# A change to a kernel

A Trainium2 kernel in Tile. Each change is traced through the code before it is run; then its result is given, and at the end why.

## The inputs

From the reference program:

~~~python
D_MODEL = 1024
BATCH = 1
SEQ = 1024
DEPTH = 1
N_META = 16
EPS = 1e-6
ATT_HEADS = 8
ATT_KV_HEADS = 2
ATT_GROUP = ATT_HEADS // ATT_KV_HEADS
HEAD_DIM = 64
WINDOW = 128
ATT_BLOCK = 128
ROPE_THETA = 10000.0
GLA_HEADS = 4
GLA_DK = 256
GLA_DV = 512
GLA_DK_HEAD = GLA_DK // GLA_HEADS
GLA_DV_HEAD = GLA_DV // GLA_HEADS
GLA_RANK = 16
GLA_TAU = 16.0
GLA_CHUNK = 16
D_FF = 2816
CONV_WIDTH = 3
ATT_Q = ATT_HEADS * HEAD_DIM
ATT_KV = ATT_KV_HEADS * HEAD_DIM
SPLIT_SIZES = (ATT_Q, ATT_KV, ATT_KV, GLA_DK, GLA_DK, GLA_DV, GLA_DV, GLA_RANK, D_MODEL, D_MODEL)
SPLIT_POINTS = tuple(int(s) for s in np.cumsum(SPLIT_SIZES)[:-1])
D_IN = int(sum(SPLIT_SIZES))
kernel_name = "hybrid_swa_sink_gla_convglu_block"
_first_inputs = setup_inputs
_narrow_inputs = setup_inputs
~~~

The reference program's inputs, by name, type and shape:

~~~text
x: float32 [1, 1024, 1024]
meta_tokens: float32 [16, 1024]
mix_norm: float32 [1, 1024]
w_in: float32 [1, 1024, 4368]
b_in: float32 [1, 4368]
w_alpha: float32 [1, 16, 256]
b_alpha: float32 [1, 256]
attn_sinks: float32 [1, 8]
gla_head_norm: float32 [1, 128]
w_proj_attn: float32 [1, 512, 1024]
w_proj_gla: float32 [1, 512, 1024]
w_out: float32 [1, 1024, 1024]
ffn_norm: float32 [1, 1024]
w_up: float32 [1, 1024, 5632]
conv_w: float32 [1, 3, 2816]
conv_b: float32 [1, 2816]
w_down: float32 [1, 2816, 1024]
final_norm: float32 [1024]
~~~

## The kernel

This version passes the check below.

~~~python
from contextlib import ExitStack
import concourse.bass as bass
import concourse.tile as tile
from concourse import mybir
from concourse.masks import make_identity
from concourse._compat import with_exitstack
F32 = mybir.dt.float32
F32R = mybir.dt.float32r
U8 = mybir.dt.uint8
I32 = mybir.dt.int32
AF = mybir.ActivationFunctionType
ALU = mybir.AluOpType
AX = mybir.AxisListType
PSUM = bass.MemoryType.PSUM
P = 128
D = 1024
KT = D // P
T = 1040
NM = 16
QS = 14
NQ = T - QS
NFF = 22
FF = 2816
EPS = 1e-6
NEG = -1.0e30
DECAY_MAX = 64.0
LAG = 2
PRB = (1, 1, 1, 1)
LEAD = 0
NPOS = 4
MA, MB = 2, 1
SPAN = 37
ATT = (1, 0, 2, 3, 4, 5, 6, 7, 8)
CF = 512
POOL_X = ()
CL = 8
AQ, AK, AV, GQ, GK, GV, GR, GL, GA, GB = 0, 512, 640, 768, 1024, 1280, 1792, 2304, 2320, 3344
TILES = [(0, NM)] + [(NM + P * i, P) for i in range(8)]
CH_ALL = [(0, 272), (272, 384), (656, 384)]
CH_Q = [(14, 258), (272, 384), (656, 384)]
CH_E = [(14, 342), (356, 342), (698, 342)]
CH_V = [(16, 340), (356, 342), (698, 342)]
LEVELS = (64, 32, 16, 8, 4, 2)
@with_exitstack
def hybrid_block(ctx, tc, x, meta, mix_norm, w_in, b_in, w_alpha, b_alpha, sinks, ghn,
                 w_pa, w_pg, w_out, ffn_norm, w_up, conv_w, conv_b, w_down, fnorm,
                 rope_c, rope_s, masks, out):
    nc = tc.nc
    pe, act, dve, pool, sp = nc.tensor, nc.scalar, nc.vector, nc.gpsimd, nc.sync
    x = x[0]
    w_in, w_up, w_down, w_out = w_in[0], w_up[0], w_down[0], w_out[0]
    w_pa, w_pg, w_alpha = w_pa[0], w_pg[0], w_alpha[0]
    out = out[0]
    def f32(ap):
        return ap.bitcast(F32)
    cp = ctx.enter_context(tc.tile_pool(name="cp", bufs=1))
    big = ctx.enter_context(tc.tile_pool(name="big", bufs=1))
    wp = ctx.enter_context(tc.tile_pool(name="wp", bufs=2))
    dp = ctx.enter_context(tc.tile_pool(name="dp", bufs=1, space=bass.MemoryType.DRAM))
    ps = ctx.enter_context(tc.tile_pool(name="ps", bufs=1, space=PSUM))
    PB = {"mm": 3, "s": 2, "pt": 1, "pv": 2}
    def bank(tag, name):
        return ps.tile([P, 512], F32, tag=tag, bufs=PB[tag], name=name)
    def split(st, hi, lo):
        act.copy(hi, st)
        dve.tensor_tensor(lo, st, f32(hi), ALU.subtract)
    def strip(parts, nk, name):
        st = wp.tile([P, KT, P], F32, tag="wst", name=f"st_{name}")
        hi = wp.tile([P, KT, P], F32R, tag="whi", name=f"hi_{name}")
        lo = wp.tile([P, KT, P], F32R, tag="wlo", name=f"lo_{name}")
        for d, s in parts(st):
            sp.dma_start(d, s)
        split(st[:, :nk], hi[:, :nk], lo[:, :nk])
        return hi, lo
    def cols(w, c0, nk):
        return lambda st: [(st[:, :nk], w[:, c0:c0 + P].rearrange("(k p) n -> p k n", p=P))]
    def dense(wt, rh, rl, nk, n, name):
        hi, lo = wt
        o = bank("mm", f"d_{name}")
        for k in range(nk):
            pe.matmul(o[:, :n], hi[:, k, :], rh(k), start=(k == 0), stop=False)
            pe.matmul(o[:, :n], hi[:, k, :], rl(k), start=False, stop=False)
            pe.matmul(o[:, :n], lo[:, k, :], rh(k), start=False, stop=(k == nk - 1))
        return o
    def rsqrt_act(dst, ms, tmp):
        act.activation(tmp, ms, AF.Sqrt, bias=eps_c[:ms.shape[0]], scale=1.0)
        dve.reciprocal(dst, tmp)
    def rsqrt_newton(y, x, t, ti):
        dve.tensor_scalar(x, x, EPS, None, ALU.add)
        dve.tensor_scalar(ti, x.bitcast(I32), 1, None, ALU.logical_shift_right)
        dve.tensor_scalar(y.bitcast(I32), ti, -1.0, 1597463007.0, ALU.mult, ALU.add)
        for _ in range(3):
            dve.tensor_tensor(t, y, y, ALU.mult)
            dve.scalar_tensor_tensor(t, t, -0.5, x, ALU.mult, ALU.mult)
            dve.scalar_tensor_tensor(y, t, 1.5, y, ALU.add, ALU.mult)
    eps_c = cp.tile([P, 1], F32, name="eps_c")
    pool.memset(eps_c, EPS)
    warm = cp.tile([P, 1], F32, name="warm")
    act.activation(warm, eps_c, AF.Sqrt)
    ident = cp.tile([P, P], F32, name="ident")
    make_identity(nc, ident)
    uh = big.tile([P, KT, T], F32R, tag="A", name="uh")
    ul = big.tile([P, KT, T], F32R, tag="B", name="ul")
    xs = [big.tile([P, 4, D], F32, tag=t, name=f"xs{t}") for t in ("C1", "C2")]
    keep = tc.alloc_tile_pool(name="keep", bufs=1)
    ks_ = [[keep.tile([P, T], F32R, name=f"ks{kv}{z}") for z in range(2)] for kv in range(2)]
    vs_ = [keep.tile([P, 10, P], F32R, name=f"vs{kv}") for kv in range(2)]
    gq = keep.tile([P, 2, T], F32, name="gq")
    gk = keep.tile([P, 2, T], F32, name="gk")
    ebl = keep.tile([P, 9, 2], F32, name="ebl")
    at0 = keep.tile([NM, 4, NM], F32, name="at0")
    y0 = keep.tile([P, 4, 2], F32, name="y0")
    gate_d = dp.tile([20 * P, NQ], F32, name="gate_d")
    gv_d = dp.tile([T, 512], F32, name="gv_d")
    early = tc.alloc_tile_pool(name="early", bufs=1)
    gbc = early.tile([P, D], F32, name="gbc")
    crow = early.tile([P, P], F32, name="crow")
    ccol = cp.tile([P, P], F32, name="ccol")
    bcol = ccol[:, 0:32]
    fcol = ccol[:, 32:40]
    cwb = ccol[:, 40:128].rearrange("p (t f) -> p t f", t=4)
    def const_load():
        rows = [(0, 4, 0, b_in[0, AQ:AQ + 256].rearrange("(j p) -> j p", p=64)),
                (0, 4, 64, b_in[0, AQ + 256:AQ + 512].rearrange("(j p) -> j p", p=64)),
                (4, 5, 0, b_in[0, AK:AK + P].rearrange("(j p) -> j p", p=P)),
                (5, 9, 0, b_in[0, GQ:GQ + 512].rearrange("(j p) -> j p", p=P)),
                (9, 13, 0, b_in[0, GR:GR + 512].rearrange("(j p) -> j p", p=P)),
                (13, 29, 0, b_in[0, GA:GA + 2048].rearrange("(j p) -> j p", p=P)),
                (29, 31, 0, b_alpha[0].rearrange("(j p) -> j p", p=P)),
                (31, 32, 0, ghn[0].rearrange("(j p) -> j p", p=P)),
                (32, 40, 0, ffn_norm[0].rearrange("(j p) -> j p", p=P)),
                (40, 106, 0, conv_w[0].rearrange("t (f p) -> (t f) p", p=P)),
                (106, 128, 0, conv_b[0].rearrange("(f p) -> f p", p=P))]
        for a, b, c, v in rows:
            sp.dma_start(crow[a:b, c:c + v.shape[1]], v)
    def const_turn():
        tp = bank("pt", "ctp")
        pe.transpose(tp[:, :P], crow, ident)
        dve.tensor_copy(ccol, tp[:, :P])
    mkf = cp.tile([P, P], F32, name="mkf")
    mkn = cp.tile([P, P], F32, name="mkn")
    mkt = early.tile([P, P], F32, name="mkt")
    mk = cp.tile([P, P], U8, name="mk")
    mu = cp.tile([P, P], U8, name="mu")
    m0f = early.tile([2, NM], F32, name="m0f")
    m0 = cp.tile([2, NM], U8, name="m0")
    ones_m = cp.tile([P, P], F32, name="ones_m")
    ones_r = cp.tile([P, 1], F32, name="ones_r")
    def mask_make():
        pool.memset(ones_m, 1.0 / D)
        pool.memset(ones_r, 1.0)
        for t, sh, cm, st, base in ((mkf, [P, P], -1, 1, 0), (mkt, [P, P], 1, -1, 0), (m0f, [2, NM], 1, -1, QS)):
            pool.memset(t, 1.0)
            pool.affine_select(out=t, in_=t, compare_op=ALU.is_ge, fill=0.0, base=base,
                               pattern=[[st, sh[1]]], channel_multiplier=cm)
        pool.tensor_scalar(mkn, mkf, -1.0, 1.0, ALU.mult, ALU.add)
        pool.tensor_copy(mk, mkt)
        pool.tensor_copy(mu, mkf)
        pool.tensor_copy(m0, m0f)
    def x_load(i):
        t0, n = TILES[i]
        sp.dma_start(xs[(i % 8) // 4][:n, i % 4], meta if i == 0 else x[t0 - NM:t0 - NM + n])
    junk = early.tile([P, D], F32, name="junk")
    def x_norm(i):
        t0, n = TILES[i]
        xt = xs[(i % 8) // 4][:n, i % 4]
        ss = early.tile([P, 3], F32, tag="ss", bufs=4, name=f"ss{i}")
        act.activation(junk[:n], xt, AF.Square, scale=1.0 / 32.0, accum_out=ss[:n, 0:1])
        rsqrt_act(ss[:n, 2:3], ss[:n, 0:1], ss[:n, 1:2])
        if i in POOL_X:
            pool.tensor_tensor(xt, xt, gbc[:n], ALU.mult)
            dve.tensor_scalar(xt, xt, ss[:n, 2:3], None, ALU.mult)
        else:
            dve.scalar_tensor_tensor(xt, xt, ss[:n, 2:3], gbc[:n], ALU.mult, ALU.mult)
    def x_turn(i):
        t0, n = TILES[i]
        xt = xs[(i % 8) // 4][:n, i % 4]
        for h in range(2):
            tp = bank("s" if h else "pv", f"tp{i}_{h}")
            for k in range(4):
                pe.transpose(tp[:, k * P:k * P + n], xt[:, (h * 4 + k) * P:(h * 4 + k + 1) * P],
                             ident[:n, :n])
            tv = tp.rearrange("p (k n) -> p k n", k=4)[:, :, :n]
            hv = uh[:, h * 4:h * 4 + 4, t0:t0 + n]
            act.copy(hv, tv)
            dve.tensor_tensor(ul[:, h * 4:h * 4 + 4, t0:t0 + n], tv, f32(hv), ALU.subtract)
    def ur(t, c0, n):
        return lambda k: t[:, k, c0:c0 + n]
    def qparts(j):
        def f(st):
            return [(st[:, :, hf * 64:hf * 64 + 64],
                     w_in[:, AQ + (j + 4 * hf) * 64:AQ + (j + 4 * hf) * 64 + 64].rearrange(
                         "(k p) n -> p k n", p=P)) for hf in range(2)]
        return f
    def pparts(i):
        def f(st):
            return [(st[hf * 64:hf * 64 + 64, 0:4],
                     w_pa[hf * 256:hf * 256 + 256, i * P:i * P + P].rearrange("(j p) n -> p j n", p=64))
                    for hf in range(2)] + \
                   [(st[:, 4:8], w_pg[:, i * P:i * P + P].rearrange("(k p) n -> p k n", p=P))]
        return f
    def gplan(a, b):
        return [(f"g{g}", cols(w_in, (GR + g * P) if g < 4 else (GA + (g - 4) * P), KT), KT) for g in range(a, b)]
    plan = [("q4", cols(w_in, AK, KT), KT)] + [(f"q{j}", qparts(j), KT) for j in range(4)]
    plan += [(f"gk{s}", cols(w_in, GK + s * P, KT), KT) for s in range(2)]
    plan += gplan(0, 4)
    plan += [(f"gq{s}", cols(w_in, GQ + s * P, KT), KT) for s in range(2)]
    plan += gplan(4, 20)
    plan += [(f"p{i}", pparts(i), KT) for i in range(KT)]
    for z in range(2):
        plan += [(f"wo{i}_{z}", cols(w_out, i * P, KT), KT) for i in range(KT)]
    for f in range(NFF):
        plan += [(f"ua{f}", cols(w_up, f * P, KT), KT), (f"uv{f}", cols(w_up, FF + f * P, KT), KT)]
    ready = []
    def fetch(m=2):
        while len(ready) < m and plan:
            nm, parts, nk = plan.pop(0)
            ready.append((nm, strip(parts, nk, nm)))
    def take(name):
        fetch(1 if name == "q4" else 2)
        nm, wt = ready.pop(0)
        assert nm == name, (nm, name)
        return wt
    def run(name, chunks, consume, between=lambda c0: None):
        wt = take(name)
        for c0, n in chunks:
            between(c0)
            consume(dense(wt, ur(uh, c0, n), ur(ul, c0, n), KT, n, f"{name}_{c0}"), c0, n)
    mask_make()
    x_load(0)
    x_load(1)
    act.dma_start(gbc, mix_norm[0].partition_broadcast(P))
    x_load(2)
    x_norm(0)
    x_norm(1)
    x_turn(0)
    x_norm(2)
    x_turn(1)
    fetch(1)
    for i in (3, 4, 5, 6, 7, 8):
        x_load(i)
        if i == CL:
            const_load()
    x_norm(3)
    x_turn(2)
    x_norm(4)
    cs = early.tile([P, T], F32, name="cs")
    sn = early.tile([P, T], F32, name="sn")
    c1 = None
    def x_more(c0):
        if c0 == 0:
            const_turn()
            x_norm(5)
            x_turn(3)
        elif c0 == 272:
            x_norm(6)
            x_turn(4)
            x_norm(7)
            x_turn(5)
            fetch(1)
        else:
            x_norm(8)
            for i in (6, 7, 8):
                x_turn(i)
            for b in range(4):
                sp.dma_start(cs[b * 32:b * 32 + 32], rope_c)
                sp.dma_start(sn[b * 32:b * 32 + 32], rope_s[(b % 2) * 32:(b % 2) * 32 + 32])
    for j in (4, 0, 1, 2, 3):
        isk = j == 4
        o0 = 0 if isk else QS
        rt = early.tile([P, T], F32, tag="rt", bufs=2, name=f"rt{j}")
        rs = early.tile([P, T], F32, tag="rs", bufs=1, name=f"rs{j}")
        run(f"q{j}", CH_ALL if isk else CH_Q,
            lambda o, c0, n: act.activation(rt[:, c0:c0 + n], o[:, :n], AF.Identity,
                                            bias=bcol[:, j:j + 1], scale=1.0),
            x_more if isk else lambda c0: None)
        if isk:
            c1 = big.tile([P, 4, NQ], F32, tag="C1", name="c1")
        for b in range(4):
            act.dma_start(rs[b * 32:b * 32 + 32, o0:], rt[(b ^ 1) * 32:(b ^ 1) * 32 + 32, o0:])
        pool.tensor_tensor(rs[:, o0:], rs[:, o0:], sn[:, o0:], ALU.mult)
        dve.tensor_tensor(rt[:, o0:], rt[:, o0:], cs[:, o0:], ALU.mult)
        if isk:
            dve.tensor_tensor(rt, rt, rs, ALU.add)
            for kv in range(2):
                r, ro = slice(kv * 64, kv * 64 + 64), slice(64 - kv * 64, P - kv * 64)
                kh, kl = ks_[kv]
                act.copy(kh[r], rt[r])
                dve.tensor_tensor(kl[r], rt[r], f32(kh[r]), ALU.subtract)
                act.copy(kh[ro], rt[r])
                pool.tensor_copy(kl[ro], f32(kl[r]))
        else:
            dve.tensor_tensor(c1[:, j, :], rt[:, o0:], rs[:, o0:], ALU.add)
    early.release()
    bgq8 = cp.tile([P, 2], F32, name="bgq8")
    dve.tensor_scalar(bgq8, bcol[:, 5:7], 0.125, None, ALU.mult)
    tm = tc.alloc_tile_pool(name="tm", bufs=1)
    btm = tm.tile([P, 656], F32, name="btm")
    act.dma_start(btm[:, 0:P], b_in[0, AV:AV + P].partition_broadcast(P))
    act.dma_start(btm[:, P:640], b_in[0, GV:GV + 512].partition_broadcast(P))
    act.dma_start(btm[:, 640:656], b_in[0, GL:GL + 16].partition_broadcast(P))
    wal = tm.tile([NM, 256], F32, name="wal")
    act.dma_start(wal, w_alpha)
    glT = tm.tile([NM, T], F32, name="glT")
    vp = tm.tile([P, P], F32, name="vp")
    pool.memset(vp, 0.0)
    def evac_gq(dst, bias, scale, s):
        return lambda o, c0, n: act.activation(dst[:, s, c0:c0 + n], o[:, :n], AF.Identity,
                                               bias=bias, scale=scale)
    def split_v(i, n, src):
        for kv in range(2):
            sv = src[:n, kv * 64:kv * 64 + 64]
            hi = vs_[kv][:n, i, kv * 64:kv * 64 + 64]
            lo = vs_[kv][:n, i, 64 - kv * 64:P - kv * 64]
            act.copy(hi, sv)
            pool.tensor_tensor(lo, sv, f32(hi), ALU.subtract)
    def tm_weights(hf):
        th = tm.tile([P, KT, 328], F32R, tag="th", name=f"th{hf}")
        tl = tm.tile([P, KT, 328], F32R, tag="tl", name=f"tl{hf}")
        for k in range(KT):
            st = tm.tile([P, 328], F32, tag="tst", bufs=2, name=f"tst{hf}_{k}")
            r = slice(k * P, k * P + P)
            if hf == 0:
                sp.dma_start(st[:, 0:P], w_in[r, AV:AV + P])
                sp.dma_start(st[:, P:328], w_in[r, GV:GV + 200])
            else:
                sp.dma_start(st[:, 0:312], w_in[r, GV + 200:GV + 512])
                sp.dma_start(st[:, 312:328], w_in[r, GL:GL + 16])
            split(st, th[:, k, :], tl[:, k, :])
        return th, tl
    def tm_run(hf, th, tl):
        for i, (t0, n) in enumerate(TILES):
            o = bank("mm", f"tm{hf}_{i}")
            for k in range(KT):
                a, b = uh[:, k, t0:t0 + n], ul[:, k, t0:t0 + n]
                pe.matmul(o[:n, :328], a, th[:, k, :], start=(k == 0), stop=False)
                pe.matmul(o[:n, :328], a, tl[:, k, :], start=False, stop=False)
                pe.matmul(o[:n, :328], b, th[:, k, :], start=False, stop=(k == KT - 1))
            tv = tm.tile([P, 328], F32, tag="tv", bufs=2, name=f"tv{hf}_{i}")
            dve.tensor_tensor(tv[:n], o[:n, :328], btm[:n, hf * 328:hf * 328 + 328], ALU.add)
            if hf == 0:
                split_v(i, n, tv)
                sp.dma_start(gv_d[t0:t0 + n, 0:200], tv[:n, P:328])
                if i == 0:
                    act.dma_start(vp[P - NM:], tv[:NM, :P])
            else:
                sp.dma_start(gv_d[t0:t0 + n, 200:512], tv[:n, 0:312])
                gp = bank("s", f"gp{i}")
                pe.transpose(gp[:NM, :n], tv[:n, 312:328], ident[:n, :n])
                act.copy(glT[:, t0:t0 + n], gp[:NM, :n])
    def gate(g, between=lambda c0: None):
        def consume(o, c0, n):
            ev = keep.tile([P, 342], F32, tag="ev", bufs=2, name=f"gev{g}_{c0}")
            act.activation(ev[:, :n], o[:, :n], AF.Silu if g < 4 else AF.Identity,
                           bias=bcol[:, 9 + g:10 + g], scale=1.0)
            sp.dma_start(gate_d[g * P:g * P + P, c0 - QS:c0 - QS + n], ev[:, :n])
        run(f"g{g}", CH_E, consume, between)
    w0 = tm_weights(0)
    run("gk0", CH_ALL, evac_gq(gk, bcol[:, 7:8], 1.0, 0))
    run("gk1", CH_ALL, evac_gq(gk, bcol[:, 8:9], 1.0, 1))
    for g in range(4):
        gate(g)
    run("gq0", CH_ALL, evac_gq(gq, bgq8[:, 0:1], 0.125, 0))
    tm_run(0, *w0)
    split_v(9, P, vp)
    w1 = tm_weights(1)
    run("gq1", CH_ALL, evac_gq(gq, bgq8[:, 1:2], 0.125, 1))
    tm_run(1, *w1)
    tb = tm.tile([P, KT * 328], F32R, tag="th", name="tb")
    tq = tm.tile([P, KT * 328], F32R, tag="tl", name="tq")
    la = f32(tb)[:, :2 * T].rearrange("p (s t) -> p s t", s=2)
    zt = f32(tq)[:, :2 * T].rearrange("p (s t) -> p s t", s=2)
    for s in range(2):
        ba = bcol[:, 29 + s:30 + s]
        for c0, n in CH_ALL:
            o = bank("s", f"z{s}_{c0}")
            pe.matmul(o[:, :n], wal[:, s * P:s * P + P], glT[:, c0:c0 + n], start=True, stop=True)
            dve.tensor_scalar(zt[:, s, c0:c0 + n], o[:, :n], ba, 0.0, ALU.add, ALU.min)
            act.activation(la[:, s, c0:c0 + n], o[:, :n], AF.Abs, bias=ba, scale=1.0)
    act.activation(la, la, AF.Exp, scale=-1.0)
    act.activation(la, la, AF.Ln, bias=1.0, scale=1.0)
    dve.tensor_tensor(la, zt, la, ALU.subtract)
    for s in range(2):
        for t0, n in TILES:
            v = la[:, s, t0:t0 + n]
            dve.tensor_tensor_scan(v, ones_r.broadcast_to([P, n]), v, 0.0, ALU.mult, ALU.add)
    def lasts(s):
        return [la[:, s, NM - 1:NM], la[:, s, NM:].rearrange("p (c n) -> p c n", n=P)[:, :, P - 1]]
    for s in range(2):
        l0, l1 = lasts(s)
        dve.tensor_copy(ebl[:, 0:1, s], l0)
        dve.tensor_copy(ebl[:, 1:9, s], l1)
    lr = tm.tile([P, 9, 2], F32, name="lr")
    dve.tensor_copy(lr, ebl)
    act.activation(ebl, ebl, AF.Exp, scale=1.0 / 16)
    at = big.tile([P, 8, 4, P], F32, tag="C2", name="at")
    pool.memset(at, 0.0)
    pool.memset(at0, 0.0)
    def grams(c, lq, lk):
        t0, n = TILES[c]
        dst = at0 if c == 0 else at[:, c - 1]
        for z in range(2):
            r = slice(z * 64, z * 64 + 64)
            o = bank("pv" if z else "s", f"gm{c}_{z}").rearrange("p (s m) -> p s m", s=4)
            for s in range(2):
                pe.matmul(o[:n, s, :n], lk(r, s), lq(r, s), start=True, stop=True)
            dve.copy_predicated(dst[:n, z * 2:z * 2 + 2, :], mu[:n, :n].unsqueeze(1).broadcast_to([n, 2, n]),
                                o[:n, 0:2, :n])
    def middle(c0, t0, nch, n):
        w = nch * n
        qk = f32(tq)[:, :4 * w].rearrange("p (z s t) -> p z s t", z=2, s=2)
        for s in range(2):
            bv = la[:, s, t0:t0 + w].rearrange("p (c n) -> p c n", n=n)
            dve.tensor_tensor(qk[:, 0, s].rearrange("p (c n) -> p c n", n=n), bv,
                              bv[:, :, n // 2 - 1:n // 2].broadcast_to([P, nch, n]), ALU.subtract)
        act.activation(qk[:, 1], qk[:, 0], AF.Exp, scale=-1.0 / 16)
        act.activation(qk[:, 0], qk[:, 0], AF.Exp, scale=1.0 / 16)
        dve.tensor_tensor(qk[:, 0], qk[:, 0], gq[:, :, t0:t0 + w], ALU.mult)
        pool.tensor_tensor(qk[:, 1], qk[:, 1], gk[:, :, t0:t0 + w], ALU.mult)
        for c in range(nch):
            grams(c0 + c, lambda r, s: qk[r, 0, s, c * n:c * n + n], lambda r, s: qk[r, 1, s, c * n:c * n + n])
    fl = tm.tile([P, 2], F32, name="fl")
    fi = tm.tile([1, 1], I32, name="fi")
    def flag_make():
        dve.tensor_reduce(fl[:, 0:1], lr.rearrange("p a b -> p (a b)"), AX.X, ALU.min)
        fp_ = bank("s", "flag")
        pe.transpose(fp_[:1, :P], fl[:, 0:1], ident)
        dve.tensor_reduce(fl[:1, 1:2], fp_[:1, :P], AX.X, ALU.min)
        dve.tensor_scalar(fi, fl[:1, 1:2], -16.0 * DECAY_MAX, None, ALU.is_lt)
    def mid_a(c0):
        if c0 == CH_E[MA][0]:
            middle(0, 0, 1, NM)
            middle(1, NM, 4, P)
    def mid_b(c0):
        if c0 == CH_E[MB][0]:
            flag_make()
            middle(5, NM + 4 * P, 4, P)
    gate(4)
    gate(5, mid_a)
    gate(6, mid_b)
    def levels(c, lmk):
        t0, n = TILES[c]
        b = la[:, :, t0:t0 + n]
        qc, kc = gq[:, :, t0:t0 + n], gk[:, :, t0:t0 + n]
        dst = at0 if c == 0 else at[:, c - 1]
        pool.memset(dst[:n], 0.0)
        def gram(lhs, qsl, oview, mask_i, m):
            mm = lmk[:n, mask_i * 64:mask_i * 64 + n // 2].rearrange("p (a m) -> p a m", m=m)
            for z in range(2):
                r = slice(z * 64, z * 64 + 64)
                o = bank("s", f"lg{c}_{mask_i}_{z}").rearrange("p (j m) -> p j m", j=4)
                for s in range(2):
                    pe.matmul(o[:n, s, :n // 2], lhs[r, s, :], qsl(r, s), start=True, stop=True)
                for s in range(2):
                    dve.copy_predicated(oview(z * 2 + s), mm,
                                        o[:n, s, :n // 2].rearrange("p (a m) -> p a m", m=m))
        for li, m in enumerate(LEVELS + (1,)):
            if m >= n:
                continue
            nb_ = n // (2 * m)
            e = tm.tile([P, 2, P], F32, tag="lv", bufs=1, name=f"lv{c}_{m}")
            bv = b.rearrange("p s (a m) -> p s a m", m=2 * m)
            ev = e[:, :, :n].rearrange("p s (a m) -> p s a m", m=2 * m)
            kv_ = kc.rearrange("p s (a m) -> p s a m", m=2 * m)
            qv_ = qc.rearrange("p s (a m) -> p s a m", m=2 * m)
            hi = 2 * m if m == 1 else m
            for s in range(2):
                rf = bv[:, s, :, hi - 1:hi].broadcast_to([P, nb_, m])
                pool.tensor_tensor(ev[:, s, :, :m], rf, bv[:, s, :, :m], ALU.subtract)
                pool.tensor_tensor(ev[:, s, :, m:], bv[:, s, :, m:], rf, ALU.subtract)
            act.activation(e[:, :, :n], e[:, :, :n], AF.Exp, scale=1.0 / 16)
            for s in range(2):
                pool.tensor_tensor(ev[:, s, :, :m], ev[:, s, :, :m], kv_[:, s, :, :m], ALU.mult)
                pool.tensor_tensor(ev[:, s, :, m:], ev[:, s, :, m:], (kv_ if m == 1 else qv_)[:, s, :, m:],
                                   ALU.mult)
            view = lambda z, q: dst[:n, z, :n].rearrange("p (a m) -> p a m", m=2 * m)[:, :, q]
            if m == 1:
                gram(kc, lambda r, s: qv_[r, s, :, 0:1], lambda z: view(z, slice(0, 1)), 6, 1)
                gram(e[:, :, :n], lambda r, s: qv_[r, s, :, 1:2], lambda z: view(z, slice(1, 2)), 7, 1)
            else:
                gram(e[:, :, :n], lambda r, s: ev[r, s, :, m:], lambda z: view(z, slice(m, 2 * m)), li, m)
    flag = nc.values_load(fi[0:1, 0:1], min_val=0, max_val=1)
    with tc.If(flag > 0):
        lmk = tm.tile([P, 512], U8, tag="lmk", name="lmk")
        lmf = tm.tile([P, 512], F32, tag="tv", bufs=2, name="lmf")
        sp.dma_start(lmf, masks)
        dve.tensor_copy(lmk, lmf)
        for c in range(9):
            levels(c, lmk)
    dq = f32(tq)[:, :2 * T].rearrange("p (s t) -> p s t", s=2)
    for s in range(2):
        act.activation(dq[:, s], la[:, s], AF.Exp, scale=1.0 / 16)
        dve.tensor_tensor(la[:, s, :NM], lr[:, 0, s:s + 1].broadcast_to([P, NM]), la[:, s, :NM], ALU.subtract)
        lc = la[:, s, NM:].rearrange("p (c n) -> p c n", n=P)
        dve.tensor_tensor(lc, lr[:, 1:, s].unsqueeze(2).broadcast_to([P, 8, P]), lc, ALU.subtract)
    for s in range(2):
        act.activation(la[:, s], la[:, s], AF.Exp, scale=1.0 / 16)
    pool.tensor_tensor(gk[:, 0], gk[:, 0], la[:, 0], ALU.mult)
    for s in range(2):
        dve.tensor_tensor(gq[:, s], gq[:, s], dq[:, s], ALU.mult)
    dve.tensor_tensor(gk[:, 1], gk[:, 1], la[:, 1], ALU.mult)
    tm.release()
    mix = tc.alloc_tile_pool(name="mix", bufs=1)
    snk = mix.tile([P, 8], F32, name="snk")
    snk8 = mix.tile([P, 8], F32, name="snk8")
    act.dma_start(snk, sinks[0].partition_broadcast(P))
    dve.tensor_scalar(snk8, snk, 8.0, None, ALU.mult)
    def attn(i, kv):
        t0, n = (QS, 2) if i == 0 else TILES[i]
        q0 = t0 - QS
        nk = NM if i == 0 else P
        r, ro = slice(kv * 64, kv * 64 + 64), slice(64 - kv * 64, P - kv * 64)
        kh, kl = ks_[kv]
        qs = mix.tile([P, 4, P], F32R, tag="qs", bufs=2, name=f"qs{i}_{kv}")
        qv = c1[r, :, q0:q0 + n]
        act.copy(qs[r, :, :n], qv)
        dve.tensor_tensor(qs[ro, :, :n], qv, f32(qs[r, :, :n]), ALU.subtract)
        yield
        sm = mix.tile([P, 4, P], F32, tag="sm", bufs=2, name=f"sm{i}_{kv}")
        smv = sm[:n, :, :nk]
        if i < 2:
            pool.memset(sm[:n], NEG)
        for hp in range(2):
            o = bank("s", f"s{i}_{kv}_{hp}").rearrange("p (j m) -> p j m", j=2)
            if i == 0:
                k0, k1, oc = 0, NM, 0
            elif i == 1:
                k0, k1, oc = 0, NM + P, P - NM
            else:
                k0, k1, oc = t0 - P, t0 + P, 0
            for jj in range(2):
                j = hp * 2 + jj
                ov = o[:n, jj, oc:oc + k1 - k0]
                pe.matmul(ov, qs[:, j, :n], kh[:, k0:k1], start=True, stop=False)
                pe.matmul(ov, qs[:, j, :n], kl[:, k0:k1], start=False, stop=True)
            hs = slice(hp * 2, hp * 2 + 2)
            if i == 0:
                dve.copy_predicated(sm[:n, hs, :NM], m0[:n].unsqueeze(1).broadcast_to([n, 2, NM]), o[:n, :, :NM])
            else:
                act.copy(sm[:, hs, oc:P], o[:, :, oc:P])
                dve.copy_predicated(sm[:, hs, :], mk[:, :P].unsqueeze(1).broadcast_to([P, 2, P]),
                                    o[:, :, P:2 * P])
        st4 = mix.tile([P, 8, 4], F32, tag="st4", bufs=2, name=f"st4_{i}_{kv}")
        mx, nb, sm4, es, rc = (st4[:n, z, :] for z in range(5))
        sk = slice(kv * 4, kv * 4 + 4)
        dve.tensor_reduce(mx, smv, AX.X, ALU.max)
        dve.tensor_tensor(mx, mx, snk8[:n, sk], ALU.max)
        dve.tensor_scalar(nb, mx, -0.125, None, ALU.mult)
        dve.tensor_tensor(es, snk[:n, sk], nb, ALU.add)
        for j in range(4):
            act.activation(sm[:n, j, :nk], sm[:n, j, :nk], AF.Exp, bias=nb[:, j:j + 1], scale=0.125,
                           accum_out=sm4[:, j:j + 1])
        act.activation(es, es, AF.Exp)
        dve.tensor_tensor(rc, sm4, es, ALU.add)
        dve.reciprocal(rc, rc)
        dve.tensor_tensor(smv, smv, rc.unsqueeze(2).broadcast_to([n, 4, nk]), ALU.mult)
        yield
        pt = bank("pt", f"pt{i}_{kv}")
        ptv = pt.rearrange("p (j m) -> p j m", j=4)[:nk, :, :n]
        for j in range(4):
            pe.transpose(pt[:nk, j * P:j * P + n], sm[:n, j, :nk], ident[:n, :n])
        hf, lf, pr1, pr3 = [mix.tile([P, 4, P], F32R, tag=f"pr{z}", bufs=PRB[z], name=f"pr{z}_{i}_{kv}") for z in range(4)]
        hv, lv = hf[:nk, :, :n], lf[:nk, :, :n]
        act.copy(hv, ptv)
        dve.tensor_tensor(lv, ptv, f32(hv), ALU.subtract)
        if i == 0:
            blocks = [(0, hv), (0, lv)]
        else:
            mb, mn = mkf.unsqueeze(1).broadcast_to([P, 4, P]), mkn.unsqueeze(1).broadcast_to([P, 4, P])
            dve.tensor_tensor(pr1, f32(hf), mn, ALU.mult)
            pool.tensor_tensor(pr3, f32(lf), mn, ALU.mult)
            dve.tensor_tensor(hf, f32(hf), mb, ALU.mult)
            pool.tensor_tensor(lf, f32(lf), mb, ALU.mult)
            vi = 9 if i == 1 else i - 1
            blocks = [(i, hf), (vi, pr1), (vi, pr3), (i, lf)]
        yield
        pv = bank("pv", f"pv{i}_{kv}").rearrange("p (j m) -> p j m", j=4)[:, :, :n]
        for bi, (vi, a) in enumerate(blocks):
            pe.matmul(pv, vs_[kv][:nk, vi, :], a, start=(bi == 0), stop=(bi == len(blocks) - 1))
        yt = mix.tile([P, 4, P], F32, tag="yt", bufs=1, name=f"yt{i}_{kv}")
        act.copy(yt[r, :, :n], pv[ro])
        dve.tensor_tensor(c1[r, :, q0:q0 + n], pv[r], yt[r, :, :n], ALU.add)
    state = [None]
    def gla(c):
        t0, n = TILES[c]
        a = at0 if c == 0 else at[:, c - 1]
        gvt = mix.tile([P, 512], F32, tag="gvt", bufs=2, name=f"gvt{c}")
        sp.dma_start(gvt[:n], gv_d[t0:t0 + n])
        grt = mix.tile([P, 4, P], F32, tag="grt", bufs=1, name=f"grt{c}")
        j0 = QS if c == 0 else 0
        q0 = t0 + j0 - QS
        sp.dma_start(grt[:, :, :n - j0], gate_d[0:4 * P, q0:q0 + n - j0].rearrange("(h p) n -> p h n", p=P))
        yield
        if c < 8:
            tp = bank("pt", f"gtp{c}")
            for s in range(2):
                pe.transpose(tp[:n, s * P:s * P + P], gk[:, s, t0:t0 + n], ident)
            ktm = mix.tile([P, 256], F32, tag="ktm", bufs=1, name=f"ktm{c}")
            act.copy(ktm[:n], tp[:n, :256])
        on = mix.tile([P, 512], F32, tag="on", bufs=1, name=f"on{c}")
        sq = mix.tile([P, 512], F32, tag="osq", bufs=1, name=f"osq{c}")
        ms = mix.tile([P, 4, 4], F32, tag="ms", bufs=2, name=f"ms{c}")
        mi = mix.tile([P, 4], I32, tag="mi", bufs=2, name=f"mi{c}")
        onv = on.rearrange("p (s z d) -> p s z d", s=2, z=2)
        for z in range(2):
            r = slice(z * 64, z * 64 + 64)
            ob = bank("pv", f"go{c}_{z}").rearrange("p (s d) -> p s d", s=4)
            for s in range(2):
                h = 2 * s + z
                pe.matmul(ob[:n, s, :], a[:n, z * 2 + s, :n], gvt[:n, h * P:h * P + P], start=True, stop=(c == 0))
                if c:
                    pe.matmul(ob[:n, s, :], gq[r, s, t0:t0 + n], state[0][r, s, :], start=False, stop=True)
            act.copy(onv[:n, :, z, :], ob[:n, 0:2, :])
        yield
        if c < 8:
            sd = bank("s", f"sd{c}")
            for h in range(4):
                r = slice((h % 2) * 64, (h % 2) * 64 + 64)
                pe.matmul(sd[r, (h // 2) * P:(h // 2) * P + P], ktm[:n, h * 64:h * 64 + 64],
                          gvt[:n, h * P:h * P + P], start=True, stop=True)
            new = mix.tile([P, 2, P], F32, tag="state", bufs=2, name=f"state{c}")
            if c == 0:
                act.copy(new, sd[:, :256].rearrange("p (s m) -> p s m", s=2))
            else:
                for s in range(2):
                    dve.scalar_tensor_tensor(new[:, s, :], state[0][:, s, :], ebl[:, c, s:s + 1],
                                             sd[:, s * P:s * P + P], ALU.mult, ALU.add)
            state[0] = new
        act.activation(sq[:n], on[:n], AF.Square, scale=float(P) ** -0.5)
        dve.tensor_reduce(ms[:n, 0], sq[:n].rearrange("p (h d) -> p h d", h=4), AX.X, ALU.add)
        rsqrt_newton(ms[:n, 1], ms[:n, 0], ms[:n, 2], mi[:n])
        dve.tensor_tensor(on[:n].rearrange("p (h d) -> p h d", h=4), on[:n].rearrange("p (h d) -> p h d", h=4),
                          ms[:n, 1].unsqueeze(2).broadcast_to([n, 4, P]), ALU.mult)
        yield
        ot = bank("pt", f"got{c}").rearrange("p (h m) -> p h m", h=4)
        for h in range(4):
            pe.transpose(ot[:, h, :n], on[:n, h * P:h * P + P], ident[:n, :n])
        dve.scalar_tensor_tensor(y0 if c == 0 else at[:, c - 1], ot[:, :, j0:n], bcol[:, 31:32],
                                 grt[:, :, :n - j0], ALU.mult, ALU.mult)
    at_side = [(i, attn(i, kv)) for i in ATT for kv in range(2)]
    gl_side = [(c, gla(c)) for c in range(9)]
    todo = [*at_side[:2 * LEAD]]
    rest, gs = at_side[2 * LEAD:], gl_side[:]
    while rest or gs:
        k = -(-len(rest) // max(len(gs), 1))
        todo += rest[:k] + gs[:1]
        rest, gs = rest[k:], gs[1:]
    live, done = [], set()
    slot = [0, 0]
    total, span = len(todo), SPAN
    def between(c0=0):
        for it in list(live):
            if (slot[0] - it[1]) % LAG == 0 and next(it[0], "end") == "end":
                live.remove(it)
                done.add(it[2])
        slot[0] += 1
        while slot[1] < total and slot[1] * span < slot[0] * total:
            g = todo[slot[1]][1]
            slot[1] += 1
            next(g)
            live.append((g, slot[0], slot[1] - 1))
    yh, yl = uh[:, :, QS:], ul[:, :, QS:]
    def split_y(dh, dl, src):
        act.copy(dh, src)
        dve.tensor_tensor(dl, src, f32(dh), ALU.subtract)
    def split_z(z):
        t0, n = CH_E[z]
        v = slice(t0 - QS, t0 - QS + n)
        split_y(yh[:, 0:4, v], yl[:, 0:4, v], c1[:, :, v])
        if z == 0:
            split_y(yh[:, 4:8, 0:2], yl[:, 4:8, 0:2], y0)
        a, b = (max(v.start - 2, 0), v.stop - 2)
        while a < b:
            c, e = a // P, min(b, (a // P + 1) * P)
            w = slice(a + 2, e + 2)
            split_y(yh[:, 4:8, w], yl[:, 4:8, w], at[:, c, :, a - c * P:e - c * P])
            a = e
    zs = [0, 1, 2]
    def last(c0):
        between(c0)
        if zs and c0 > CH_E[zs[0]][0]:
            t0, n = CH_E[zs[0]]
            if all(k in done for k, (i, _) in enumerate(todo) if TILES[i][0] < t0 + n):
                split_z(zs.pop(0))
    for g in range(7, 20):
        gate(g, last if g == 19 else between)
    while live or slot[1] < total:
        between()
    while zs:
        split_z(zs.pop(0))
    mix.release()
    keep.release()
    p2 = tc.alloc_tile_pool(name="p2", bufs=1)
    mh = [big.tile([P, 4, NQ], F32R, tag=t, name=f"mh{t}") for t in ("C1", "C2")]
    ml = p2.tile([P, KT, NQ], F32R, name="ml")
    hT = p2.tile([P, KT, NQ], F32, name="hT")
    def x_in(i):
        t0, n = TILES[i]
        xt = p2.tile([P, D], F32, tag="xt", bufs=1, name=f"x2_{i}")
        j0 = QS if i == 0 else 0
        sp.dma_start(xt[:n], meta if i == 0 else x[t0 - NM:t0 - NM + n])
        for h in range(2):
            tp = bank("s", f"tx{i}_{h}").rearrange("p (k n) -> p k n", k=4)
            for k in range(4):
                pe.transpose(tp[:, k, :n], xt[:n, (h * 4 + k) * P:(h * 4 + k + 1) * P], ident[:n, :n])
            act.copy(hT[:, h * 4:h * 4 + 4, t0 + j0 - QS:t0 + n - QS], tp[:, :, j0:n])
    for i in range(KT):
        hi, lo = take(f"p{i}")
        if i:
            x_in(i)
        for t0, n in CH_E:
            c0 = t0 - QS
            ms_ = []
            for gi in range(2):
                sg = p2.tile([P, 342], F32, tag=f"sg{gi}", bufs=2, name=f"sg{gi}_{i}_{c0}")
                g = 4 + gi * 8 + i
                sp.dma_start(sg[:, :n], gate_d[g * P:g * P + P, c0:c0 + n])
                act.activation(sg[:, :n], sg[:, :n], AF.Sigmoid)
                o = dense((hi[:, gi * 4:gi * 4 + 4], lo[:, gi * 4:gi * 4 + 4]), lambda k: yh[:, gi * 4 + k, c0:c0 + n], lambda k: yl[:, gi * 4 + k, c0:c0 + n],
                          4, n, f"pj{gi}_{i}_{c0}")
                dve.tensor_tensor(sg[:, :n], sg[:, :n], o[:, :n], ALU.mult)
                ms_.append(sg)
            pool.tensor_tensor(ms_[0][:, :n], ms_[0][:, :n], ms_[1][:, :n], ALU.add)
            mv = mh[i // 4][:, i % 4, c0:c0 + n]
            act.copy(mv, ms_[0][:, :n])
            dve.tensor_tensor(ml[:, i, c0:c0 + n], ms_[0][:, :n], f32(mv), ALU.subtract)
    x_in(0)
    x_in(8)
    sqa = [p2.tile([P, 342], F32, tag=f"sq{z}", bufs=1, name=f"sqa{z}") for z in range(3)]
    def wout(i, wt, zs):
        for z in zs:
            t0, n = CH_E[z]
            c0 = t0 - QS
            o = dense(wt, lambda k: mh[k // 4][:, k % 4, c0:c0 + n], lambda k: ml[:, k, c0:c0 + n], KT, n,
                      f"wo{i}_{c0}")
            hv = hT[:, i, c0:c0 + n]
            dve.tensor_tensor(hv, hv, o[:, :n], ALU.add)
            if i == 0:
                act.activation(sqa[z][:, :n], hv, AF.Square)
            else:
                sq = p2.tile([P, 342], F32, tag="sg0", bufs=2, name=f"sq{i}_{z}")
                act.activation(sq[:, :n], hv, AF.Square)
                pool.tensor_tensor(sqa[z][:, :n], sqa[z][:, :n], sq[:, :n], ALU.add)
    u2h = big.tile([P, KT, NQ], F32R, tag="A", name="u2h")
    u2l = big.tile([P, KT, NQ], F32R, tag="B", name="u2l")
    def norm2(z):
        t0, n = CH_E[z]
        c0 = t0 - QS
        ac = sqa[z]
        o = bank("s", f"n2_{z}")
        pe.matmul(o[:, :n], ones_m, ac[:, :n], start=True, stop=True)
        act.activation(ac[:, :n], o[:, :n], AF.Sqrt, bias=eps_c, scale=1.0)
        dve.reciprocal(ac[:, :n], ac[:, :n])
        for i in range(KT):
            ut = p2.tile([P, 342], F32, tag="sg1", bufs=2, name=f"ut{z}_{i}")
            dve.scalar_tensor_tensor(ut[:, :n], hT[:, i, c0:c0 + n], fcol[:, i:i + 1], ac[:, :n],
                                     ALU.mult, ALU.mult)
            act.copy(u2h[:, i, c0:c0 + n], ut[:, :n])
            (dve if i % 2 else pool).tensor_tensor(u2l[:, i, c0:c0 + n], ut[:, :n], f32(u2h[:, i, c0:c0 + n]),
                                                   ALU.subtract)
    for zs in ((0, 1), (2,)):
        for i in range(KT):
            wout(i, take(f"wo{i}_{zs[0] // 2}"), zs)
        if zs == (0, 1):
            norm2(0)
            norm2(1)
    ha = [big.tile([P, 4, D], F32, tag=t, name=f"ha{t}") for t in ("C1", "C2")]
    for i in range(8):
        if i == NPOS:
            norm2(2)
        for h in range(2):
            tp = bank(("pt", "pv", "s", "pv")[(2 * i + h) % 4] if i < NPOS else "pv" if h else "pt", f"th{i}_{h}")
            for k in range(4):
                pe.transpose(tp[:, k * P:k * P + P], hT[:, h * 4 + k, 2 + i * P:2 + i * P + P], ident)
            (dve.tensor_copy if h else act.copy)(ha[i // 4][:, i % 4, h * 512:h * 512 + 512], tp)
    p2.release()
    fp = tc.alloc_tile_pool(name="fp", bufs=1)
    G = 2
    def up(f):
        wa, wv = take(f"ua{f}"), take(f"uv{f}")
        av = fp.tile([P, NQ], F32, tag="av", bufs=1, name=f"av{f}")
        cv = fp.tile([P, NQ], F32, tag="cv", bufs=2, name=f"cv{f}")
        gh = fp.tile([P, D], F32R, tag="gh", bufs=3, name=f"gh{f}")
        gl = fp.tile([P, D], F32R, tag="gl", bufs=3, name=f"gl{f}")
        def part_a(z):
            t0, n = CH_E[z]
            c0 = t0 - QS
            o = dense(wa, lambda k: u2h[:, k, c0:c0 + n], lambda k: u2l[:, k, c0:c0 + n], KT, n, f"ua{f}_{c0}")
            act.copy(av[:, c0:c0 + n], o[:, :n])
            act.activation(cv[:, c0:c0 + n], o[:, :n], AF.Identity, bias=cwb[:, 3, f:f + 1], scale=cwb[:, 2, f:f + 1])
            c1_, e = max(c0, 2), c0 + n
            w = cv[:, c1_:e]
            dve.scalar_tensor_tensor(w, av[:, c1_ - 1:e - 1], cwb[:, 1, f:f + 1], w, ALU.mult, ALU.add)
            dve.scalar_tensor_tensor(w, av[:, c1_ - 2:e - 2], cwb[:, 0, f:f + 1], w, ALU.mult, ALU.add)
            act.activation(w, w, AF.Gelu_apprx_tanh)
        def part_v(z):
            t0, n = CH_V[z]
            c0 = t0 - QS
            w = cv[:, c0:c0 + n]
            o = dense(wv, lambda k: u2h[:, k, c0:c0 + n], lambda k: u2l[:, k, c0:c0 + n], KT, n, f"uv{f}_{c0}")
            dve.tensor_tensor(w, w, o[:, :n], ALU.mult)
            act.copy(gh[:, c0 - 2:c0 - 2 + n], w)
            dve.tensor_tensor(gl[:, c0 - 2:c0 - 2 + n], w, f32(gh[:, c0 - 2:c0 - 2 + n]), ALU.subtract)
        for p, z in (((0, 0), (0, 1), (1, 0), (1, 1), (0, 2), (1, 2)) if f == 0 else
                     ((0, 0), (0, 1), (0, 2), (1, 0), (1, 1), (1, 2))):
            (part_v if p else part_a)(z)
        st = wp.tile([P, KT, P], F32, tag="wst", name=f"std{f}").rearrange("p k n -> p (k n)")
        sp.dma_start(st, w_down[f * P:f * P + P])
        dh = fp.tile([P, D], F32R, tag="dh", bufs=3, name=f"dh{f}")
        dl = fp.tile([P, D], F32R, tag="dl", bufs=3, name=f"dl{f}")
        split(st, dh, dl)
        return gh, gl, dh, dl
    def final(i, fs):
        hv = ha[i // 4][:, i % 4, :]
        fo = fp.tile([P, NQ], F32, tag="cv" if i % 2 else "fo", bufs=2, name=f"fo{i}")
        dve.tensor_tensor(fs[:, 2:3], fs[:, 0:1], fs[:, 1:2], ALU.add)
        rsqrt_act(fs[:, 3:4], fs[:, 2:3], fs[:, 4:5])
        if i == 7:
            for c in range(0, D, 512):
                dve.scalar_tensor_tensor(fo[:, c:c + 512], hv[:, c:c + 512], fs[:, 3:4], fbc[:, c:c + 512],
                                         ALU.mult, ALU.mult)
                sp.dma_start(out[i * P:i * P + P, c:c + 512], fo[:, c:c + 512])
            return
        act.activation(fo[:, CF:D], hv[:, CF:], AF.Identity, scale=fs[:, 3:4])
        pool.tensor_tensor(fo[:, CF:D], fo[:, CF:D], fbc[:, CF:], ALU.mult)
        dve.scalar_tensor_tensor(fo[:, :CF], hv[:, :CF], fs[:, 3:4], fbc[:, :CF], ALU.mult, ALU.mult)
        sp.dma_start(out[i * P:i * P + P], fo[:, :D])
    def down(grp, gn, last):
        held = None
        for i in range(8):
            hv = ha[i // 4][:, i % 4, :]
            for h in range(2):
                o = bank("pv" if h else "s", f"dn{gn}_{i}_{h}")
                hs = slice(h * 512, h * 512 + 512)
                ts = slice(i * P, i * P + P)
                for gi, (gh, gl, dh, dl) in enumerate(grp):
                    pe.matmul(o, gh[:, ts], dh[:, hs], start=(gi == 0), stop=False)
                    pe.matmul(o, gh[:, ts], dl[:, hs], start=False, stop=False)
                    pe.matmul(o, gl[:, ts], dh[:, hs], start=False, stop=(gi == len(grp) - 1))
                dve.tensor_tensor(hv[:, hs], hv[:, hs], o, ALU.add)
                if last:
                    if h == 0:
                        jk = fp.tile([P, NQ], F32, tag="av", bufs=1, name=f"jk2_{i}")
                        fs = fp.tile([P, 5], F32, tag="fs", bufs=2, name=f"fs{i}")
                    act.activation(jk[:, hs], hv[:, hs], AF.Square, scale=1.0 / 32.0, accum_out=fs[:, h:h + 1])
            if last:
                if held:
                    final(*held)
                held = (i, fs)
        if last:
            final(*held)
    fbc = fp.tile([P, D], F32, name="fbc")
    act.dma_start(fbc, fnorm.partition_broadcast(P))
    for f0 in range(0, NFF, G):
        grp = [up(f) for f in range(f0, f0 + G)]
        down(grp, f0, f0 + G >= NFF)
    fp.release()
_INS = ['x', 'meta_tokens', 'mix_norm', 'w_in', 'b_in', 'w_alpha', 'b_alpha', 'attn_sinks', 'gla_head_norm',
        'w_proj_attn', 'w_proj_gla', 'w_out', 'ffn_norm', 'w_up', 'conv_w', 'conv_b', 'w_down', 'final_norm']
_OUTS = [((1, 1024, 1024), 'float32')]
def _constants():
    import numpy as np
    inv = (10000.0 ** (-np.arange(32) / 32.0)).astype(np.float32)
    ang = (np.arange(T, dtype=np.float32)[:, None] * inv[None, :]).astype(np.float32).astype(np.float64)
    cos = np.ascontiguousarray(np.cos(ang).T.astype(np.float32))
    sin = np.sin(ang).T.astype(np.float32)
    sin2 = np.ascontiguousarray(np.concatenate([-sin, sin], 0))
    r = np.arange(P)
    masks = np.zeros((P, 8 * 64), np.float32)
    for li, m in enumerate(LEVELS):
        second = r[(r // m) % 2 == 1]
        masks[:, li * 64:li * 64 + 64] = ((r[:, None] // (2 * m) == second[None, :] // (2 * m))
                                          & ((r[:, None] // m) % 2 == 0))
    even, odd = r[0::2], r[1::2]
    masks[:, 6 * 64:7 * 64] = r[:, None] == even[None, :]
    masks[:, 7 * 64:8 * 64] = (r[:, None] == odd[None, :]) | (r[:, None] == odd[None, :] - 1)
    return {"rope_c": cos, "rope_s": sin2, "masks": masks}
def kernel(**inputs):
    import numpy as _np
    import concourse.bacc as _bacc
    import concourse.tile as _tile
    from concourse import mybir as _mybir
    from concourse.bass_utils import run_bass_kernel_spmd as _run
    nc = _bacc.Bacc("TRN2", target_bir_lowering=False, num_devices=1)
    arrays, args = {}, []
    named = [(n, _np.ascontiguousarray(inputs[n])) for n in _INS] + list(_constants().items())
    for name, a in named:
        arrays[f"in_{name}_dram"] = a
        args.append(nc.dram_tensor(f"in_{name}_dram", a.shape, _mybir.dt.from_np(a.dtype), kind="ExternalInput").ap())
    for i, (shape, dtype) in enumerate(_OUTS):
        dt = _mybir.dt.from_np(_np.dtype(dtype))
        args.append(nc.dram_tensor(f"out_{i}_dram", shape, dt, kind="ExternalOutput").ap())
    with _tile.TileContext(nc) as tc:
        hybrid_block(tc, *args)
    r = _run(nc, [arrays], core_ids=[0])
    got = tuple(r.results[0][f"out_{i}_dram"] for i in range(len(_OUTS)))
    return got[0]
~~~

## The check

Each version is built for the chip and then run in the instruction-level simulator with its race detector on. The run must end, and the outputs must be finite and agree with the reference within bounds. A version can fail by a data race, a semaphore race, a deadlock, NaN or inf, wrong values, a read of memory that it has not written, or a refusal by the build. The simulator fills memory that was never written with NaN and refuses most reads of bytes that still belong to an earlier tile. Tile gives a tile its slot at its first write; tiles of one tag take their slots in the order in which the code first writes them, while other ready work may be reordered; a deadlock over slots is found when the kernel is built. The race detector takes semaphore waits and drains, with what follows from them, as order. Queue order serves between TensorE's matmuls and transposes, except in the row-tile case below; on another engine it does not order a compute instruction's write after an earlier compute instruction's read, whatever the distance. It also counts as data races, when nothing orders them, two engines on one PSUM bank and 32-partition quadrant, reads included; two matmuls from different row tiles of one tiling mode into one bank and quadrant; and two Pool instructions in which different Q7 cores both read or both write the same 16 partitions, the cores being counted from each operand's start partition. A wait on an engine's compute instruction covers its earlier compute instructions. Most reads of SBUF or PSUM bytes last written under another tensor's name are refused, padding included.

## Change 1, to the kernel above

~~~diff
--- before.py
+++ after.py
@@ -649,7 +649,7 @@
     slot = [0, 0]
     total, span = len(todo), SPAN
     def between(c0=0):
-        for it in list(live):
+        for it in list(live)[::-1]:
             if (slot[0] - it[1]) % LAG == 0 and next(it[0], "end") == "end":
                 live.remove(it)
                 done.add(it[2])
~~~

### Trace

1. The diff has one hunk: in `between`, `list(live)` becomes `list(live)[::-1]`. Within one slot the youngest due generator now advances first. Affected is the code order of `attn` and `gla` stages, hence tags `pt` (1 bank), `pv` (2), `s` (2), `pr0..pr3` (1 each), `on`, `osq`, `ktm`, `grt`, `yt` (1 each), and Python's `state[0]`. No shape or index changes.

2. Iteration safety: the reversed slice is a copy, so `live.remove(it)` does not disturb the loop. `done` is a set, so order there is harmless. Closed.

3. Launch slots. `todo` is attn, attn, gla, repeated: total 27, `SPAN` 37. Entry m launches at the least s with 37m < 27s. This gives entries 0..8: 1, 2, 3, 5, 6, 7, 9, 10, 11; entries 9..14: 13, 14, 16, 17, 18, 20. Entry 14: 14*37 = 518, 19*27 = 513, so s = 20. The start stage runs at s; since the launch follows the increment, the next pieces run in calls s, s+2 and s+4.

4. Does `state[0]` get read before its producer? gla(c) sets it in call s+2; gla(c+1) reads it in its call s', and the launches 3, 7, 11, 16, 20 are at least 4 apart. Call 18 sets state 3, call 20 reads it for gla(4). Closed by those numbers.

5. What does gla(c+1) meet in the call that finishes gla(c)? In calls 7, 11 and 20, gla(c+1)'s first piece coincides with gla(c)'s last. Before the change the older went first. Now `act.copy(onv[:n, :, z, :], ob[:n, 0:2, :])` for c+1 is written before `pe.transpose(ot[:, h, :n], on[:n, ...])` for c. `on` has one slot, so the new first write must wait until the later-written transposes read the old tile. Tile may run those first if they are ready, so this alone is not a cycle; what those transposes need must be checked.

6. Call 7: order is gla(1), attn entry 3, gla(0). `pt` order: gtp1, pt of entry 3, got0. Entry 3 evacuates its `pt` into `pr0`, last held by entry 1, whose `pv` matmuls come in call 6, ahead of go1. They finish, `pr0` frees, `pt` frees, got0 runs, `on` frees. Closed. Call 11: entry 6 (s = 9) follows entry 4 (s = 6), whose `pv` comes in call 10. Closed likewise.

7. Call 16: gla(3) starts its first piece, while gla(2) ended in call 15, so `on` is not inverted. Entry 10's `pr0` waits for entry 9's `pv` in call 17, behind go3; go3 evacuates freely. Closed.

8. Call 20: due are entry 14 = gla(4), entry 13 (s = 18, second resume), and entry 11 = gla(3) (s = 16, last piece), now in that order. Entry 12 (s = 17) did its transpose stage in call 19 and does its `pv` stage in call 21.
   - gla(4): gtp4 takes `pt` and leaves through `ktm`, last read in call 18. go4_0 and go4_1 take both `pv` banks; each leaves only through `act.copy` into `on4`.
   - `on4` waits for `on3`, whose last readers are the got3 transposes.
   - got3 needs the only `pt` bank, behind entry 13's `pt` in code order.
   - Entry 13's `pt` leaves through `act.copy(hv, ptv)` into `pr0`, `PRB = (1, 1, 1, 1)`, held by entry 12.
   - Entry 12's `hf` is released by `pe.matmul(pv, vs_[kv][:nk, vi, :], a, ...)` in call 21, whose `pv` bank comes after go4_0 and go4_1, which hold both.

9. Can any edge be dodged? The first writes of one tag keep code order, so entry 12's `pv` cannot pass go4, nor got3 pass entry 13's `pt`. go4's matmuls need only `at`, `gvt`, `gq` and `state[0]`, not `on`. Even if go4 were delayed, entry 12's bank would still come after both tiles, which can only be evacuated into `on4`. The ring is closed.

10. Did the older order have the ring? There got3 came before entry 13's `pt`, so `on3` freed without entry 12; go4 left, entry 12 got its bank, then `pr0` and `pt` freed. The reversal alone adds the edge from got3 to entry 13.

11. Forecast: no wrong value arises from `state[0]`, and Tile would order the remaining accesses. The certain fault is the slot cycle of call 20, `on` → `pt` → `pr0` → `pv` → `on`, independent of data and found while the kernel is built. The version should fail by deadlock.

Verdict before the run: it deadlocks (chance of passing: 4 in 100).

### Result

The version deadlocked.

~~~text
DeadlockException: Deadlock detected!
Tile grt4_5222 (needed by I-5223, InstDMACopy from kernel.py::592) is waiting for a slot of tag 'grt' of pool 'mix' (bufs=1); all of that tag's slots are held by grt3_4948.
Tile on4_5257 (needed by I-5266, InstTensorCopy from kernel.py::613) is waiting for a slot of tag 'on' of pool 'mix' (bufs=1); all of that tag's slots are held by on3_4983.
Tile got3_5288 (needed by I-5289, InstMatmult from kernel.py::637) is waiting for a slot of tag 'pt' of pool 'ps' (bufs=1); all of that tag's slots are held by pt4_1_5273.
Tile pr0_4_1_5278 (needed by I-5282, InstTensorCopy from kernel.py::564) is waiting for a slot of tag 'pr0' of pool 'mix' (bufs=1); all of that tag's slots are held by pr0_4_0_5210.
Tile pv4_0_5359 (needed by I-5360, InstMatmult from kernel.py::579) is waiting for a slot of tag 'pv' of pool 'ps' (bufs=2); all of that tag's slots are held by go4_0_5261, go4_1_5267.
Tile gvt7_6066 (needed by I-6067, InstDMACopy from kernel.py::588) is waiting for a slot of tag 'gvt' of pool 'mix' (bufs=2); all of that tag's slots are held by gvt5_5500, gvt6_5786.
Tile sm6_0_5611 (needed by I-5617, InstTensorCopy from kernel.py::540) is waiting for a slot of tag 'sm' of pool 'mix' (bufs=2); all of that tag's slots are held by sm5_0_5331, sm5_1_5398.
Tile qs7_1_5984 (needed by I-5985, InstTensorCopy from kernel.py::516) is waiting for a slot of tag 'qs' of pool 'mix' (bufs=2); all of that tag's slots are held by qs6_1_5706, qs7_0_5845.
Tile hi_p2_6701 (needed by I-6706, InstTensorCopy from kernel.py::65) is waiting for a slot of tag 'whi' of pool 'wp' (bufs=2); all of that tag's slots are held by hi_p0_6379, hi_p1_6582.
Tile st_p4_6966 (needed by I-6969, InstDMACopy from kernel.py::72) is waiting for a slot of tag 'wst' of pool 'wp' (bufs=2); all of that tag's slots are held by st_p2_6700, st_p3_6833.
If the tiles on a line above must be live at the same time, raise bufs= for their tag or give some of them another tag.
[cut]
~~~

## Trying a fix

Step 8 names the ring: on4 waits for on3, got3 for pt4_1, pr0_4_1 for pr0_4_0, and pv4_0 for go4_0 and go4_1. A second `on` slot lets both go4 banks leave before got3, cutting the ring where the two gla tiles overlap and keeping the youngest-first order.

~~~diff
--- before.py
+++ after.py
@@ -598,5 +598,5 @@
             ktm = mix.tile([P, 256], F32, tag="ktm", bufs=1, name=f"ktm{c}")
             act.copy(ktm[:n], tp[:n, :256])
-        on = mix.tile([P, 512], F32, tag="on", bufs=1, name=f"on{c}")
+        on = mix.tile([P, 512], F32, tag="on", bufs=2, name=f"on{c}")
         sq = mix.tile([P, 512], F32, tag="osq", bufs=1, name=f"osq{c}")
         ms = mix.tile([P, 4, 4], F32, tag="ms", bufs=2, name=f"ms{c}")
~~~

With two slots, on(c+1) waits only for got(c-1), at least four calls earlier; the `pv` stages it rests on also precede go(c+1). So go4 leaves, pv4_0 follows, then `pr0`, `pt` and got3. The slot adds 2048 bytes per partition: `mix` reaches about 34 KB against about 37 KB for the released `tm`, so it should fit. A later ring is the remaining risk, but launches of successive gla generators stay at least four apart. Chance of passing: 92 in 100.

The patched version passed the check.

The run confirms that one more `on` slot breaks the ring, that the extra 2048 bytes per partition fit, and that no later ring forms; the patched version was not run on a chip. The patch cures the fault for the check, adds no ordering and keeps the youngest-first order, giving up only that memory. The count in the forecast holds: gla launches fall at 3, 7, 11, 16, 20, 24, 28, 32 and 36.

## Why change 1 failed

The deciding rule is from the check's text: tiles of one tag are first written in code order, so a tile cannot overtake an earlier one of its tag, however ready its instructions are. The older order protected the single `on` slot, because within one call of `between` a finishing `gla` generator wrote its last transposes before a younger generator took the `pt` bank or refilled `on`.

On a chip. The build stops while the instructions are being ordered, so no program exists and nothing reaches a chip.

The trace in hindsight. Step 8 decided it, with step 9 closing the ways out. Recounting `slot[1] * span < slot[0] * total` with 37 and 27 gives launches 16, 17, 18 and 20 for entries 11 to 14, as written, and calls 7, 11 and 16 do resolve as steps 6 and 7 say. Step 10's claim that only the edge from `got3` to entry 13's `pt` is new holds too, since `on4` already waited for `on3` and go4 already preceded entry 12's `pv`. The first result settles that Tile found no order around the ring. The doubt about `state[0]`, closed in step 4, was not run in the failing version, but the patched version keeps the reversed order and passed with its values within bounds.

To carry over. When a change reorders interleaved generators that share tags with few slots, list each tag's first writes in the new order and follow, from every waiting tile, what its holder needs in order to be released. Do this at each call where a new tile's generator now runs before the one that drains the old tile, because some such calls resolve and others close a ring.
